# A change to a kernel

A Trainium2 kernel in Tile. Each change is traced through the code before it is run; then its result is given, and at the end why.

## The inputs

From the reference program:

~~~python
D_MODEL = 1024
BATCH = 1
SEQ = 512
DEPTH = 2
N_HEADS = 4
HEAD_DIM = 64
BR_WIDTH = N_HEADS * HEAD_DIM
N_BRANCH = 5
N_MEM = 256
ROPE_THETA = 10000.0
EPS = 1e-6
Q_BLOCK = 128
DSA_TOPK_MAX = 256
IDX_HEADS = 4
IDX_DIM = 32
KV_LATENT = 128
NSA_KV_DIM = 64
CMP_LEN = 32
CMP_STRIDE = 16
CMP_HIDDEN = 128
SLC_BLOCK = 64
SLC_TOPN = 16
WINDOW = 512
FORCE_SCORE = 1e4
N_IN = sum(n for _, n in IN_LAYOUT)
kernel_name = 'gated_parallel_hybrid_trunk'
_drawn_inputs = setup_inputs
def setup_inputs(seed: int = 0) -> dict:
    key = jax.random.key(seed)
    ks = jax.random.split(key, 24)
    f32 = jnp.float32
    def nrm(k, shape, fan_in):
        return jax.random.normal(k, shape, f32) * fan_in ** -0.5
    def gain(k, shape):
        return 1.0 + 0.02 * jax.random.normal(k, shape, f32)
    return {
        'x': jax.random.normal(ks[0], (BATCH, SEQ, D_MODEL), f32),
        'mem': jax.random.normal(ks[1], (BATCH, N_MEM, D_MODEL), f32),
        'positions': jnp.broadcast_to(jnp.arange(SEQ, dtype=jnp.int32), (BATCH, SEQ)),
        'norm_g': gain(ks[2], (DEPTH, D_MODEL)),
        'w_in': nrm(ks[3], (DEPTH, D_MODEL, N_IN), D_MODEL),
        'kv_norm': gain(ks[4], (DEPTH, KV_LATENT)),
        'w_uk': nrm(ks[5], (DEPTH, KV_LATENT, BR_WIDTH), KV_LATENT),
        'w_uv': nrm(ks[6], (DEPTH, KV_LATENT, BR_WIDTH), KV_LATENT),
        'fox_bias': jnp.linspace(1.0, 4.0, N_HEADS, dtype=f32)[None, :] + 0.1 * jax.random.normal(ks[7], (DEPTH, N_HEADS), f32),
        'nsa_pe_k': 0.1 * jax.random.normal(ks[8], (DEPTH, CMP_LEN, NSA_KV_DIM), f32),
        'nsa_pe_v': 0.1 * jax.random.normal(ks[9], (DEPTH, CMP_LEN, NSA_KV_DIM), f32),
        'nsa_wc1_k': nrm(ks[10], (DEPTH, CMP_LEN * NSA_KV_DIM, CMP_HIDDEN), CMP_LEN * NSA_KV_DIM),
        'nsa_wc2_k': nrm(ks[11], (DEPTH, CMP_HIDDEN, NSA_KV_DIM), CMP_HIDDEN),
        'nsa_wc1_v': nrm(ks[12], (DEPTH, CMP_LEN * NSA_KV_DIM, CMP_HIDDEN), CMP_LEN * NSA_KV_DIM),
        'nsa_wc2_v': nrm(ks[13], (DEPTH, CMP_HIDDEN, NSA_KV_DIM), CMP_HIDDEN),
        'mem_norm': gain(ks[14], (DEPTH, D_MODEL)),
        'w_mem_kv': nrm(ks[15], (DEPTH, D_MODEL, 2 * BR_WIDTH), D_MODEL),
        'w_branch': nrm(ks[16], (DEPTH, N_BRANCH, BR_WIDTH, D_MODEL), BR_WIDTH),
        'w_out': nrm(ks[17], (DEPTH, D_MODEL, D_MODEL), D_MODEL),
        'final_norm': gain(ks[18], (D_MODEL,)),
    }
def setup_inputs(seed=0):
    import zlib
    import numpy as np
    out = dict(_drawn_inputs(seed))
    spreads = {}
    factors = {'norm_g': 3.679,
     'kv_norm': 8.0,
     'nsa_pe_k': 8.0,
     'nsa_pe_v': 4.06,
     'mem_norm': 8.0,
     'final_norm': 2.911}
    for name, (base, spread) in spreads.items():
        noise = np.random.default_rng([zlib.crc32(name.encode()), seed]).standard_normal(out[name].shape)
        drawn = base * np.exp(spread * noise) if base else spread * noise
        out[name] = jnp.asarray(drawn.astype(out[name].dtype))
    for name, factor in factors.items():
        out[name] = (out[name] * factor).astype(out[name].dtype)
    return out
~~~

## The kernel

This version passes the check below. Parts that the changes do not touch are left out, as marked.

~~~python
from contextlib import ExitStack, nullcontext
from types import SimpleNamespace
import numpy as np
import concourse.bass as bass
import concourse.tile as tile
from concourse import mybir
from concourse._compat import with_exitstack
F32 = mybir.dt.float32
F32R = mybir.dt.float32r
BF16 = mybir.dt.bfloat16
I32 = mybir.dt.int32
AF = mybir.ActivationFunctionType
OP = mybir.AluOpType
AX = mybir.AxisListType
PSUM = bass.MemoryType.PSUM
L = 2
D = 1024
T = 512
KT = 8
NB = 4
NM = 256
EPS = 1e-6
NEG = -1e30
REPL = -3e38
NST = 23
IN_LAYOUT = (
    ('dsa_q', 256), ('dsa_ckv', 128), ('idx_q', 128), ('idx_k', 32), ('idx_w', 4), ('dsa_z', 256),
    ('fox_q', 256), ('fox_k', 256), ('fox_v', 256), ('fox_f', 4), ('fox_z', 256),
    ('sb_q', 256), ('sb_k', 256), ('sb_v', 256), ('sb_z', 256),
    ('nsa_q', 256), ('nsa_kc', 64), ('nsa_vc', 64), ('nsa_ks', 64), ('nsa_vs', 64),
    ('nsa_kw', 64), ('nsa_vw', 64), ('nsa_g', 12), ('nsa_z', 256),
    ('mem_q', 256), ('mem_z', 256), ('merge', 5120),
)
OFF = {}
# ... lines 35 to 38 left out
FOXF, IDX_W, GATES = 96, 100, 104
def _tiles():
    t = {}
    a = np.arange
    def c(name, idx):
        return OFF[name] + np.asarray(idx)
# ... lines 45 to 61 left out
    for p in range(2):
        for n in ('sb_q', 'sb_k', 'sb_v', 'fox_q', 'fox_k', 'fox_v', 'mem_q', 'dsa_q', 'nsa_q', 'dsa_z', 'fox_z', 'sb_z', 'nsa_z', 'mem_z'):
            t[n, p] = c(n, 128 * p + a(128))
    for n in range(5):
        for m in range(8):
            t['merge', n, m] = c('merge', n * 1024 + m * 128 + a(128))
    return t
PAIRS = [('v2', 'iq'), ('k1', 'k2')]
PAIRS += [(('sb_q', 0), ('sb_k', 0)), (('sb_q', 1), ('sb_k', 1))]
PAIRS += [('ckv', 'v1'), (('dsa_q', 0), ('dsa_q', 1)), (('nsa_q', 0), ('nsa_q', 1))]
PAIRS += [(('fox_q', 0), ('fox_k', 0)), (('fox_q', 1), ('fox_k', 1)), (('mem_q', 0), ('mem_q', 1))]
PAIRS += [((z, 0), (z, 1)) for z in ('dsa_z', 'fox_z', 'sb_z', 'nsa_z', 'mem_z')]
PAIRS += [(('merge', n, 2 * m), ('merge', n, 2 * m + 1)) for n in range(5) for m in range(4)]
VTOK = ['sb_v', 'fox_v']
CH = {}
# ... lines 77 to 82 left out
NCH = len(CH)
V_NG, V_MG, V_KV, V_FB, V_PK, V_PV, V_L = 0, 8, 16, 17, 18, 34, 50
V_FIN = 2 * V_L
V_INV, V_OQ, V_OK, V_BD = (V_FIN + i for i in range(8, 12))
V_N = V_BD + 12
# ... lines 88 to 96 left out
        def cols(idx):
            o = np.zeros((KT, 128, 128), f)
            ok = idx >= 0
            o[:, :, ok] = w3[:, :, idx[ok]]
            return o.transpose(1, 0, 2)
# ... lines 102 to 165 left out
def trunk(ctx: ExitStack, tc: tile.TileContext, xt, memt, pos, wall, small, vec, ca, cb, out, dbg=None):
    nc = tc.nc
    dep_info = mybir.DependencyInfo(mybir.DependencyClass.NoSync, mybir.DependencyReason.DATA)
    def after(ins, *earlier):
        for e in earlier:
            if e is not None:
                tc.add_manual_dep(ins.ins, e.ins.name, dep_info, reason="issue order")
    def pool(name, bufs=1, **kw):
        return ctx.enter_context(tc.tile_pool(name=name, bufs=bufs, **kw))
    const = pool("const")
    big = pool("big")
    wts = pool("wts")
# ... lines 178 to 180 left out
    ps = pool("ps", space=PSUM)
    dr = pool("dr", space=bass.MemoryType.DRAM)
    def slot(name, dt=F32, shape=(128, 512)):
        return st.tile(list(shape), dt, name=name, tag="st")
    def bank(name, tag, shape=(128, 512)):
        return ps.tile(list(shape), F32, name=name, tag=tag, bufs={"pj": 3, "S": 2, "T": 3}[tag])
    xs = big.tile([128, KT, T], F32, name="x0", tag="xa")
    posi = slot("posi", I32)
    VEC = const.tile([128, V_N], F32, name="VEC")
# ... lines 190 to 194 left out
    CA = const.tile([128, 896], F32, name="CA")
    nc.sync.dma_start(CA, ca)
    ident = CA[:, 0:128]
    MB = CA[:, 128:640]
# ... lines 199 to 201 left out
    def vcol(c, n=1):
        return VEC[:, c:c + n]
    ones1 = const.tile([128, 1], F32, name="ones1")
    nc.vector.memset(ones1, 1.0)
    identb = const.tile([128, 128], BF16, name="identb")
    sbm = const.tile([128, 256], BF16, name="sbm")
    ntri = const.tile([128, 128], F32R, name="ntri")
    nones = const.tile([128, 128], F32R, name="nones")
    def cast_constants():
        cbs = st.tile([128, 512], F32, name="cbs", tag="st")
        nc.sync.dma_start(cbs, cb[:, 0:512])
        nc.scalar.activation(identb, ident, AF.Copy)
        nc.scalar.activation(sbm, cbs[:, 0:256], AF.Copy)
        nc.scalar.activation(ntri, cbs[:, 256:384], AF.Copy)
        nc.scalar.activation(nones, cbs[:, 384:512], AF.Copy)
    def mm(out_, lhsT, rhs, start, stop, **kw):
        return nc.tensor.matmul(out_, lhsT, rhs, start=start, stop=stop, **kw)
    def mm3(out_, whi, wlo, rhi, rlo, start, stop):
        mm(out_, whi, rhi, start, False)
        mm(out_, whi, rlo, False, False)
        return mm(out_, wlo, rhi, False, stop)
    def split(raw, hi, lo, scale=None):
        if scale is None:
            nc.scalar.activation(hi, raw, AF.Copy)
            nc.vector.tensor_sub(lo, raw, hi.bitcast(F32))
        else:
            nc.scalar.activation(hi, raw, AF.Copy, scale=scale)
            nc.vector.scalar_tensor_tensor(lo, raw, scale, hi.bitcast(F32), op0=OP.mult, op1=OP.subtract)
    def load(l, key, half):
        with early():
            r = wts.tile([128, 1024], F32, name="wraw", tag="raw", bufs=2)
            nc.sync.dma_start(r, wall[l, CH[key], :, 1024 * half:1024 * half + 1024])
        return r
    def wload(l, key, half):
        r = load(l, key, half)
        with early():
            hi = wts.tile([128, 1024], F32R, name="whi", tag="whi", bufs=3)
            lo = wts.tile([128, 1024], F32R, name="wlo", tag="wlo", bufs=3)
            split(r, hi, lo)
        return hi, lo
    prio = [3000]
    def early():
        return tc.high_priority(offset=prio[0]) if prio[0] else nullcontext()
    def rsqrt4(ss, n, cols):
        v = sm.tile([128, 4], F32, name="rs_v")[:, :cols]
        nc.vector.tensor_scalar(v, ss, 1.0 / n, EPS, op0=OP.mult, op1=OP.add)
        a = sm.tile([128, 4], I32, name="rs_a")[:, :cols]
        nc.vector.tensor_scalar(a, v.bitcast(I32), 1, None, op0=OP.logical_shift_right)
        b = sm.tile([128, 4], I32, name="rs_b")[:, :cols]
        nc.vector.tensor_scalar(b, a, -1.0, 1597463007.0, op0=OP.mult, op1=OP.add)
        y = b.bitcast(F32)
        for _ in range(3):
            t1 = sm.tile([128, 4], F32, name="rs_t")[:, :cols]
            nc.vector.scalar_tensor_tensor(t1, y, -0.5, y, op0=OP.mult, op1=OP.mult)
            t2 = sm.tile([128, 4], F32, name="rs_u")[:, :cols]
            nc.vector.tensor_mul(t2, t1, v)
            y2 = sm.tile([128, 4], F32, name="rs_y")[:, :cols]
            nc.vector.scalar_tensor_tensor(y2, t2, 1.5, y, op0=OP.add, op1=OP.mult)
            y = y2
        return y
    def rowb(cols_ap, n):
        p = bank("rowb", "T")
        for i in range(n):
            nc.tensor.transpose(p[:, 128 * i:128 * i + 128], cols_ap[:, i:i + 1].to_broadcast([128, 128]), ident)
        return p
    def sumsq(tiles, n):
        p = bank("ssq", "T")[:, :4]
        last = None
        for k, sq in enumerate(tiles):
            for i in range(n):
                m = mm(p[:, i:i + 1], sq[:, 128 * i:128 * i + 128], ones1, last is None, k == len(tiles) - 1, skip_group_check=True)
                after(m, last)
                last = m
        return p[:, :n]
    def squares(xs):
        a = None
        for x in xs:
            s = slot("sq")[:, :x.shape[1]]
            nc.scalar.activation(s, x, AF.Square)
            if a is None:
                a = s
            else:
                nc.vector.tensor_add(a, a, s)
        return a
    def rows_sb(p, n, name):
        r = slot(name)[:, :n]
        nc.scalar.activation(r, p[:, :n], AF.Copy)
        return r
    def rotary_tables():
        posf = slot("posf")
        nc.vector.tensor_copy(posf, posi)
        TWO_PI = 6.283185307179586
# ... lines 294 to 296 left out
        MAGIC = 12582912.0
# ... lines 298 to 308 left out
        tabs.cosQ = const.tile([128, T], F32, name="cosQ")
        tabs.sinQ = const.tile([128, T], F32, name="sinQ")
        tabs.rot = dr.tile([128, 2, T], F32, name="rot")
# ... lines 312 to 315 left out
    def memory_rows():
        rmem = const.tile([128, NM], F32, name="rmem")
        memp = [slot("memx", shape=(128, 2, NM)) for _ in range(4)]
        for j in range(4):
            nc.sync.dma_start(memp[j], memt[:, 2 * j:2 * j + 2])
        y = rsqrt4(sumsq([squares([memp[k // 2][:, k % 2] for k in range(KT)])], 2), D, 2)
        nc.scalar.activation(rmem, rowb(y, 2)[:, :NM], AF.Copy)
        tabs.rmem = rmem
        yield
    state = {"tanh": [], "ln": [], "set": None, "set2": None, "lnphase": False}
    def lnexp(*a, **k):
        i = nc.scalar.activation(*a, **k)
        after(i, state["set"])
        state["ln"].append(i)
        return i
    def tanh(*a, **k):
        i = nc.scalar.activation(*a, **k)
        after(i, state["set2"])
        state["tanh"].append(i)
        return i
    def ln_phase():
        s1 = nc.scalar.preload_act_table_set("natural_log_exp_and_others")
        after(s1, *state["tanh"])
        state.update(tanh=[], ln=[], set=s1, set2=None, lnphase=True)
    def tanh_phase():
        s2 = nc.scalar.preload_act_table_set("exp_and_others")
        after(s2, *state["ln"])
        state.update(set2=s2, lnphase=False)
    def gate(o, x):
        if state["lnphase"]:
            lnexp(o, x, AF.Exp, scale=-1.0)
            lnexp(o, o, AF.Ln, bias=ones1)
            lnexp(o, o, AF.Exp, scale=-1.0)
            return 2.0, OP.mult
        tanh(o, x, AF.Tanh, scale=0.5)
        return 1.0, OP.add
    def gated(out_, x, y):
        g = wk.tile([128, T], F32, name="G", tag="G", bufs=3)[:x.shape[0], :x.shape[1]]
        c, op = gate(g, x)
        nc.vector.scalar_tensor_tensor(out_, g, c, y, op0=op, op1=OP.mult)
    def rope(p):
        sw = slot("sw")
        for r in range(0, 128, 64):
            a, b = slice(r, r + 32), slice(r + 32, r + 64)
            nc.scalar.activation(sw[a], p[b], AF.Copy)
            nc.scalar.activation(sw[b], p[a], AF.Copy)
        t1 = slot("rt1")
        nc.vector.tensor_mul(t1, p, tabs.cosQ)
        nc.vector.tensor_mul(sw, sw, tabs.sinQ)
        nc.vector.tensor_add(t1, t1, sw)
        return t1
    def rope_index(x, r, cosI, sinI):
        p = bank("sw_p", "T")[r]
        mm(p, perm[r, r], x[r], True, True)
        t1 = slot("rt1")
        t2 = slot("rt2")
        nc.vector.tensor_mul(t1[r], x[r], cosI[r])
        nc.vector.tensor_mul(t2[r], p, sinI[r])
        nc.vector.tensor_add(t1[r], t1[r], t2[r])
        return t1
    f32 = lambda ap: ap.bitcast(F32)
    lower, upper = slice(0, 64), slice(64, 128)
    def low(o, raw, hi, scale):
        if scale is None:
            nc.vector.tensor_sub(o, raw, f32(hi))
        else:
            nc.vector.scalar_tensor_tensor(o, raw, scale, f32(hi), op0=OP.mult, op1=OP.subtract)
    def q_stack(r, scale=0.125):
        res = []
        for a, b in ((lower, upper), (upper, lower)):
            s = slot("Qs", F32R)
            nc.scalar.activation(s[a], r[a], AF.Copy, scale=scale)
            low(s[b], r[a], s[a], scale)
            res.append(s)
        return res
    def k_stack(r, outs, kl):
        for s, a, b in ((outs[0], lower, upper), (outs[1], upper, lower)):
            nc.scalar.activation(s[a], r[a], AF.Copy)
            nc.scalar.activation(s[b], r[a], AF.Copy)
            low(kl[a], r[a], s[a], None)
    def shared_k(r, a):
        b = upper if a is lower else lower
        s = slot("Ks", F32R)
        kl = slot("Kl", F32R)
        nc.scalar.activation(s[a], r[a], AF.Copy)
        nc.scalar.activation(s[b], r[a], AF.Copy)
        low(kl[a], r[a], s[a], None)
        low(kl[b], r[a], s[a], None)
        return s, kl
    def hl(raw, scale=None, n=T):
        hi = slot("hi", F32R)[:, :n]
        lo = slot("lo", F32R)[:, :n]
        split(raw, hi, lo, scale)
        return hi, lo
    def qk(out_, Q, Ks, Kl, e, qs, ks, stop=True):
        r = slice(64 * e, 64 * e + 64)
        a = mm(out_, Q[:, qs], Ks[:, ks], True, False)
        b = mm(out_, Q[r, qs], Kl[r, ks], False, stop)
        return a, b
    def proj(w, hh, n=T):
        whi, wlo = w
        p = bank("pj", "pj")[:, :n]
        for k in range(KT):
            mm3(p, whi[:, 128 * k:128 * k + 128], wlo[:, 128 * k:128 * k + 128], hh[0][:, k], hh[1][:, k], k == 0, k == KT - 1)
        return p
    def proj_tok(l, key, hh, ntok, o):
        w = [wload(l, key, 0), wload(l, key, 1)]
        for t in range(ntok):
            p = bank("pj", "pj")[:, :256]
            for k in range(KT):
                hi, lo = w[k // 4]
                c = slice(256 * (k % 4), 256 * (k % 4) + 256)
                ts = slice(128 * t, 128 * t + 128)
                mm(p, hh[0][:, k, ts], hi[:, c], k == 0, False)
                mm(p, hh[1][:, k, ts], hi[:, c], False, False)
                mm(p, hh[0][:, k, ts], lo[:, c], False, k == KT - 1)
            evac(o[:, t], p)
            yield
    cnt = [0]
    def evac(o, i):
        cnt[0] += 1
        if cnt[0] % 2:
            nc.scalar.activation(o, i, AF.Copy)
        else:
            nc.vector.tensor_copy(o, i)
    def softmax_p(S, n, mask, sums):
        P = wk.tile([128, T], F32, name="P", tag="P", bufs=3)[:, :n]
        nm = sm.tile([128, 1], F32, name="nm", bufs=6)
        nc.vector.tensor_tensor_reduce(P, S, mask, -1.0, 3e38, OP.add, OP.min, nm)
        nc.scalar.activation(P, P, AF.Exp, bias=nm, scale=-1.0, accum_out=sums)
        return P
    def transposed(P, nblk):
        pt = bank("pt", "T")
        for j in range(nblk):
            nc.tensor.transpose(pt[:, 128 * j:128 * j + 128], P[:, 128 * j:128 * j + 128], ident)
        o = wk.tile([128, T], F32, name="PT", tag="PT", bufs=3)[:, :128 * nblk]
        evac(o, pt[:, :128 * nblk])
        return o
    def pv(Y, pr, e, V, PT, nblk, last):
        for j in range(nblk):
            m = mm(Y[64 * e:64 * e + 64, pr], V(j), PT[:, 128 * j:128 * j + 128], j == 0, j == nblk - 1)
            if j == 0 and last.get(e) is not None:
                after(m, last[e])
        last[e] = m
    def causal_block(i, heads, sums, mask, V, res):
        n = 128 * (i + 1)
        Y, last = None, {}
        for h in range(4):
            S = bank("S", "S")
            heads(h, i, S[:, :max(n, 256)], slice(128 * i, 128 * i + 128), slice(0, max(n, 256)))
            P = softmax_p(S[:, :n], n, mask, sums[:, h:h + 1])
            PT = transposed(P, i + 1)
            if Y is None:
                Y = bank("Y", "T", (128, 2, 128))
# ... lines 470 to 473 left out
    def inv_sums(sums, n):
        r = sm.tile([128, 16], F32, name="rsum", bufs=3)[:, :n]
        nc.vector.tensor_scalar(r, sums, 1e-30, None, op0=OP.max)
        nc.vector.reciprocal(r, r)
        return r
    def head_rows(r, gate=None):
        rb_ = sm.tile([128, 4, 64], F32, name="rb_", bufs=1)
        rr = r[:, :, None].to_broadcast([128, 4, 64])
        if gate is None:
            nc.scalar.activation(rb_, rr, AF.Copy)
        else:
            nc.vector.tensor_mul(rb_, rr, gate[:, :, None].to_broadcast([128, 4, 64]))
        p = bank("hr", "T", (128, 2, 128))
        for pr in range(2):
            nc.tensor.transpose(p[:, pr], rb_[:, 2 * pr:2 * pr + 2].rearrange("p h d -> p (h d)"), ident)
        return p
    def finish_y(y, i, Yhl):
        c = slice(128 * i, 128 * i + 128)
        split(y, Yhl[0][:, :, c], Yhl[1][:, :, c])
    def y_tiles():
        a = wk.tile([128, 2, T], F32R, name="yhi", tag="yhi", bufs=2)
        b = wk.tile([128, 2, T], F32R, name="ylo", tag="ylo", bufs=2)
        return a, b
    def yt(name, bufs=2):
        return sm.tile([128, 2, 128], F32, name=name, bufs=bufs)
    def gated_y(i, Y, r, Z, Yhl):
        rows = head_rows(r)
        g = yt("g")
        nc.vector.tensor_mul(g, rows, Z[:, :, 128 * i:128 * i + 128])
        y = yt("y")
        nc.vector.tensor_mul(y, Y, g)
        finish_y(y, i, Yhl)
    xspill = dr.tile([128, KT, T], F32, name="xspill")
    tabs = SimpleNamespace()
    def run(gen):
        for _ in gen:
            pass
    def weave(*gens):
        live = [[0.0, 1.0 / n, k, g] for k, (g, n) in enumerate(gens)]
        while live:
            w = min(live, key=lambda x: (x[0], x[2]))
            w[0] += w[1]
            if next(w[3], "end") == "end":
                live.remove(w)
    def chain(*gens):
        for g in gens:
            yield from g
    def layer(l, xs, ssq):
        vo = l * V_L
        lv = SimpleNamespace()
        def norm():
            lv.wsm = wk.tile([128, 704], F32, name="wsm", tag="wsm", bufs=1)
            nc.sync.dma_start(lv.wsm, small[l])
            rb = rows_sb(rowb(rsqrt4(ssq, D, 4), 4), T, "rb")
            h_hi = big.tile([128, KT, T], F32R, name="h_hi", tag="hhi")
            h_lo = big.tile([128, KT, T], F32R, name="h_lo", tag="hlo")
            for k in range(KT):
                hr = slot("hr")
                nc.vector.scalar_tensor_tensor(hr, xs[:, k], vcol(vo + V_NG + k), rb, op0=OP.mult, op1=OP.mult)
                split(hr, h_hi[:, k], h_lo[:, k])
            lv.hh = (h_hi, h_lo)
        def pj(key, half=0):
            return proj(wload(l, key, half), lv.hh)
        def silu2(key, res):
            Z = wk.tile([128, 2, T], F32, name="Z", tag="Z", bufs=2)
            res.append(Z)
            for p in range(2):
                z = pj((key, 0), p)
                gated(Z[:, p], z, z)
                yield
        def merge(b, Yhl, first=False, last=False):
            for half in range(2):
                wb = wload(l, f'wb{b}', half)
                for m in range(4 * half, 4 * half + 4):
                    gp = pj(('merge', b, 2 * (m // 2)), m % 2)
                    G = wk.tile([128, T], F32, name="G", tag="G", bufs=3)
                    gc, gop = gate(G, gp)
                    p = bank("pj", "pj")
                    for k in range(2):
                        c = slice(512 * k + 128 * (m % 4), 512 * k + 128 * (m % 4) + 128)
                        mm3(p, wb[0][:, c], wb[1][:, c], Yhl[0][:, k], Yhl[1][:, k], k == 0, k == 1)
                    acc = lv.acc[:, m]
                    if first:
                        nc.vector.scalar_tensor_tensor(acc, G, gc, p, op0=gop, op1=OP.mult)
                    else:
                        pr = wk.tile([128, T], F32, name="prod", tag="prod", bufs=2)
                        nc.vector.scalar_tensor_tensor(pr, G, gc, p, op0=gop, op1=OP.mult)
                        nc.vector.tensor_add(acc, acc, pr)
                    if last:
                        g = slot("g_hi", F32R), slot("g_lo", F32R)
                        split(acc, *g)
                        lv.g.append(g)
                    yield
        def small_proj():
# ... lines 568 to 570 left out
            for k, o in enumerate((cosI, sinI)):
                nc.sync.dma_start(o, bass.AP(tensor=rot.tensor, offset=rot[0:1, k].offset, ap=[[0, 4], [64 * T, 2], [4 * T, 16], [1, T]]))
            p = pj('v2')
            lv.v2 = slot("v2")
            nc.scalar.activation(lv.v2, p, AF.Copy)
            yield
            iq = slot("iq")
            nc.scalar.activation(iq, pj('v2', 1), AF.Copy)
            lv.smt = sm.tile([128, NB, 32], F32, name="smt", bufs=1)
            pt = bank("smt_p", "T")
            for i in range(NB):
                nc.tensor.transpose(pt[:, 32 * i:32 * i + 32], lv.v2[fr, 128 * i:128 * i + 128], ident[fr, fr])
            nc.vector.tensor_copy(lv.smt, pt[:, :128].rearrange("p (i c) -> p i c", c=32))
            lv.wI = sm.tile([128, NB, 4], F32, name="wI", bufs=1)
# ... lines 585 to 594 left out
            nc.scalar.activation(khi[r], kr[r], AF.Copy)
            for c in (64, 96):
                nc.vector.tensor_sub(Ki[c:c + 32], kr[r], f32(khi[r]))
            qr = rope_index(iq, slice(0, 128), cosI, sinI)
            qhi = slot("qhi", F32R)
            nc.scalar.activation(qhi, qr, AF.Copy)
            yield
            a = {i: wk.tile([128, 128 * (i + 1)], F32, name=f"score{i}", tag=f"score{i}", bufs=1) for i in range(1, NB)}
            for h in range(4):
                Qi = slot("Qi", F32R)
                r = slice(32 * h, 32 * h + 32)
                for c in (0, 64):
                    nc.scalar.activation(Qi[c:c + 32], qr[r], AF.Copy)
                    nc.vector.tensor_sub(Qi[c + 32:c + 64], qr[r], f32(qhi[r]))
                for i in range(1, NB):
                    n = 128 * (i + 1)
                    S = bank("S", "S")[:, :n]
                    mm(S, Qi[:, 128 * i:128 * i + 128], Ki[:, 0:n], True, True)
                    if h == 0:
                        nc.vector.tensor_scalar(a[i], S, 0.0, lv.wI[:, i, 0:1], op0=OP.max, op1=OP.mult)
                    else:
                        R = wk.tile([128, T], F32, name="R", tag="P", bufs=3)[:, :n]
                        nc.scalar.activation(R, S, AF.Relu)
                        nc.vector.scalar_tensor_tensor(a[i], R, lv.wI[:, i, h:h + 1], a[i], op0=OP.mult, op1=OP.add)
                yield
            for i in range(1, NB):
                nc.vector.tensor_add(a[i][:, 128 * i:], a[i][:, 128 * i:], tri)
            lv.work = a
            lv.sel_mask = [tri]
        fr = slice(96, 128)
        def forget_gates():
            u = slot("fu")
            nc.vector.tensor_scalar(u[fr], lv.v2[fr], VEC[fr, vo + V_FB:vo + V_FB + 1], None, op0=OP.add)
            fe = slot("fe")
            nc.scalar.activation(fe[fr], u[fr], AF.Abs)
            lnexp(fe[fr], fe[fr], AF.Exp, scale=-1.0)
            lnexp(fe[fr], fe[fr], AF.Ln, bias=ones1[fr])
            nc.vector.scalar_tensor_tensor(u[fr], u[fr], 0.0, fe[fr], op0=OP.min, op1=OP.subtract)
            nc.vector.memset(fe[fr], 1.0)
            nc.vector.tensor_tensor_scan(lv.v2[fr], fe[fr], u[fr], 0.0, OP.mult, OP.add)
        def forget_rows():
            chi = slot("chi", F32R)
            clo = slot("clo", F32R)
            split(lv.v2[fr], chi[fr], clo[fr])
            cbt = slot("cbt")
            nc.sync.dma_start(cbt[fr], cb[fr, 512:1024])
            sel = slot("sel", F32R)
            nc.scalar.activation(sel[fr], cbt[fr], AF.Copy)
            lv.FE = []
            for k, oc in ((0, V_OQ), (2, V_OK)):
                p = bank("fox_e", "pj")
                mm(p, sel[fr, 128 * k:128 * k + 128], chi[fr], True, False)
                mm(p, sel[fr, 128 * k + 128:128 * k + 256], clo[fr], False, True)
                e_ = slot("FE", F32R)
                nc.vector.tensor_scalar(e_, p, vcol(oc), None, op0=OP.add)
                lv.FE.append(e_)
        def topk():
            for r in range(16):
                for i in range(1, NB):
                    m8 = sm.tile([128, 8], F32, name="m8", bufs=4)
                    nc.vector.max(m8, lv.work[i])
                    nc.vector.match_replace(lv.work[i], m8, lv.work[i], REPL)
                    yield
            for i in range(1, NB):
                nc.vector.tensor_scalar(lv.work[i], lv.work[i], -2e38, NEG, op0=OP.is_ge, op1=OP.mult)
                lv.sel_mask.append(lv.work[i])
                yield
        def qk_pair(qkey, pr, Q, K, Kl):
            Q += q_stack(pj((qkey, pr)))
            yield
            p = pj((qkey, pr), 1)
            kk = [slot("Ks", F32R) for _ in range(3)]
            k_stack(p, kk, kk[2])
            K += kk[:2]
            Kl.append(kk[2])
            yield
        def sb_pair(pr):
            yield from qk_pair('sb_q', pr, lv.QC, lv.KC, lv.KlC)
        def sb_v():
            lv.VC = wk.tile([128, NB, 256], F32, name="VC", tag="v", bufs=1)
            yield from proj_tok(l, 'sb_v', lv.hh, NB, lv.VC)
        def sb_attn(pr):
            SPW = [512, 384, 256, 256]
            if pr == 0:
                sp = big.tile([128, 6, T], F32R, name="sp", tag="xa")
                lv.SP = [[sp[:, 2 * min(j, 2) + s, 256 * (j == 3):256 * (j == 3) + SPW[j]] for s in range(2)] for j in range(4)]
                for s in range(2):
                    nc.vector.memset(f32(lv.SP[3][s][:, 0:128]), 0.0)
            SP = lv.SP
            Y = None
            for e in range(2):
                h = 2 * pr + e
                r = slice(64 * e, 64 * e + 64)
                for j in (3, 2, 1, 0):
                    n = SPW[j]
                    q0 = T - n
                    w = T - 128 * j
                    z = bank("sbz", "S" if j % 2 else "T")[:, :n]
                    ks = slice(128 * j, 128 * j + 128)
                    mm(z, lv.KC[h][:, ks], lv.QC[h][:, q0:], True, False)
                    mm(z, lv.KlC[pr][r, ks], lv.QC[h][r, q0:], False, False)
                    mw = n - w + 128
                    mm(z[:, :mw], identb, sbm[:, 256 - mw:], False, True)
                    zw = z[:, n - w:]
                    t = wk.tile([128, T], F32, name="sp_t", tag="P", bufs=3)[:, :w]
                    nc.scalar.activation(t, zw, AF.Abs)
                    lnexp(t, t, AF.Exp, scale=-1.0)
                    lnexp(t, t, AF.Ln, bias=ones1)
                    nc.vector.scalar_tensor_tensor(t, zw, 0.0, t, op0=OP.max, op1=OP.add)
                    shi, slo = (x[:, n - w:] for x in SP[j])
                    nc.vector.tensor_copy(shi, t)
                    nc.vector.tensor_sub(slo, t, f32(shi))
                    for jj in range(3, j - 1, -1):
                        nn = SPW[jj]
                        lhs = ntri if jj == j else nones
                        for s in range(2):
                            mm(z[:, n - nn:], lhs, SP[jj][s], False, jj == j and s == 1,
                               skip_group_check=True)
                    a = wk.tile([128, T], F32, name="sb_a", tag="PT", bufs=3)[:, :w]
                    lnexp(a, zw, AF.Exp)
                    if Y is None:
                        Y = bank("Yc", "T")
                    mm(Y[64 * e:64 * e + 64, 128 * j:], lv.VC[:, j, 64 * h:64 * h + 64], a, j == 3, j == 0, skip_group_check=True)
                    yield
            if pr == 0:
                lv.YC = y_tiles()
            y = slot("yC")
            nc.vector.tensor_mul(y, Y, lv.ZC[0][:, pr])
            split(y, lv.YC[0][:, pr], lv.YC[1][:, pr])
        def dsa_proj():
            p = pj('ckv')
            ck = slot("ck")
            nc.scalar.activation(ck, p, AF.Copy)
            csq = slot("csq")
            nc.scalar.activation(csq, ck, AF.Square)
            yield
            y = rsqrt4(sumsq([csq], 4), 128, 4)
            lv.QA, lv.KA, lv.KlA = [], [], []
            for pr in range(2):
                lv.QA += q_stack(rope(pj(('dsa_q', 0), pr)))
                yield
            rows = rowb(y, 4)
            nc.vector.scalar_tensor_tensor(ck, ck, vcol(vo + V_KV), rows, op0=OP.mult, op1=OP.mult)
            ch, cl = hl(ck)
            yield
            uhi = wts.tile([128, 512], F32R, name="uhi", tag="whi", bufs=3)
            ulo = wts.tile([128, 512], F32R, name="ulo", tag="wlo", bufs=3)
            split(lv.wsm[:, 0:512], uhi, ulo)
            for pr in range(2):
                p = bank("pj", "pj")
                c = slice(128 * pr, 128 * pr + 128)
                mm3(p, uhi[:, c], ulo[:, c], ch, cl, True, True)
                kk = [slot("Ks", F32R) for _ in range(3)]
                k_stack(rope(p), kk, kk[2])
                lv.KA += kk[:2]
                lv.KlA.append(kk[2])
            lv.VA = wk.tile([128, NB, 256], F32, name="VA", tag="v", bufs=1)
            for t in range(NB):
                p = bank("pj", "pj")[:, :256]
                ts = slice(128 * t, 128 * t + 128)
                mm(p, ch[:, ts], uhi[:, 256:], True, False)
                mm(p, cl[:, ts], uhi[:, 256:], False, False)
                mm(p, ch[:, ts], ulo[:, 256:], False, True)
                evac(lv.VA[:, t], p)
            yield
        def dsa_attn():
            lv.YA = y_tiles()
            for i in range(NB):
                sums = sm.tile([128, 4], F32, name="sumsA", bufs=3)
                res = []
                yield from causal_block(i, lambda h, i_, o, qs, ks: qk(o, lv.QA[h], lv.KA[h], lv.KlA[h // 2], h % 2, qs, ks), sums,
                                        lv.sel_mask[i], lambda h, j: lv.VA[:, j, 64 * h:64 * h + 64], res)
                gated_y(i, res[0], inv_sums(sums, 4), lv.ZA[0], lv.YA)
            if dbg is not None:
                dump(nc, dbg, l, 0, lv.YA)
        def nsa_proj():
            kr = rope(pj('k1'))
            yield
            XK = slot("XK")
            XV = slot("XV")
            for X, src in ((XK, kr), (XV, lv.v2)):
                nc.scalar.activation(X[0:64], src[0:64], AF.Copy)
                nc.scalar.activation(X[64:128, 0:T - 1], src[0:64, 1:T], AF.Copy)
            lv.KS = shared_k(kr, upper)
            xbs = []
            for X, pc in ((XK, V_PK), (XV, V_PV)):
                xb = slot("xb", shape=(128, 16, 32))
                nc.vector.memset(xb[:, :, 31:32], 0.0)
                src = bass.AP(tensor=X.tensor, offset=X.offset, ap=[X.ap[0], [2, 16], [16, 31]])
                nc.vector.tensor_add(xb[:, :, 0:31], src, vcol(vo + pc, 16)[:, :, None].to_broadcast([128, 16, 31]))
                xbs.append(xb)
            lv.KW = shared_k(rope(pj('k1', 1)), lower)
            yield
            p = pj('ckv', 1)
            vraw = slot("vraw")
            nc.scalar.activation(vraw, p, AF.Copy)
            hid = bank("hid", "pj")[0:64, :128]
            for c, key in enumerate(('wc1k', 'wc1v')):
                for half in range(2):
                    r = load(l, key, half)
                    for m in range(8):
                        mm(hid[32 * c:32 * c + 32], xbs[c][:, 8 * half + m], r[:, 128 * m:128 * m + 128],
                           half == 0 and m == 0, half == 1 and m == 7)
            ht = sm.tile([64, 128], F32, name="ht", bufs=1)
            gated(ht, hid, hid)
            yield
            pt = bank("vt", "T")
            for j in range(NB):
                nc.tensor.transpose(pt[:, 128 * j:128 * j + 128], vraw[:, 128 * j:128 * j + 128], ident)
            lv.VSW = slot("VSW")
            nc.vector.tensor_copy(lv.VSW, pt)
            qr = [rope(pj(('nsa_q', 0)))]
            lv.QD = q_stack(qr[0])
            yield
            hp = bank("hidT", "T")[:, :64]
            nc.tensor.transpose(hp, ht, ident[0:64, 0:64])
            hT = sm.tile([128, 32 * 5], F32, name="hT", bufs=1)
            nc.scalar.activation(hT[:, 0:32], hp[:, 0:32], AF.Copy, scale=0.5)
            nc.vector.tensor_scalar(hT[:, 32:160].rearrange("p (r n) -> p r n", n=32), hp[:, None, 32:64].to_broadcast([128, 4, 32]),
                                    0.5, None, op0=OP.mult)
            qr.append(rope(pj(('nsa_q', 0), 1)))
            lv.QD += q_stack(qr[1])
            yield
            kcb = []
            kp = bank("kcp", "T")[:, :32]
            mm(kp, lv.wsm[:, 512:640], hT[:, 0:32], True, True)
            for pr in range(2):
                kb = sm.tile([128, 4, 32], F32, name=f"kcb{pr}", bufs=1)
                nc.vector.scalar_tensor_tensor(kb, kp[:, None, :].to_broadcast([128, 4, 32]), 0.125,
                                               vcol(V_BD + 4 + 4 * pr, 4)[:, :, None].to_broadcast([128, 4, 32]), op0=OP.mult, op1=OP.mult)
                kcb.append(kb.rearrange("p a b -> p (a b)"))
            vp = bank("vcp", "T")[:, :64]
            mm(vp, hT[:, 32:160], lv.wsm[:, 640:704], True, True)
            vcb = sm.tile([128, 4, 64], F32, name="vcb", bufs=1)
            nc.vector.tensor_mul(vcb, vp[:, None, :].to_broadcast([128, 4, 64]), vcol(V_BD, 4)[:, :, None].to_broadcast([128, 4, 64]))
            Sc = bank("Sc", "S")
            for pr in range(2):
                mm(Sc, kcb[pr], qr[pr], pr == 0, pr == 1)
            ST = slot("ST")
            evac(ST, Sc)
            yield
            Sp = bank("Sp", "S", (128, NB, 4, 32))
            for i in range(NB):
                nc.tensor.transpose(Sp[:, i], ST[:, 128 * i:128 * i + 128], ident)
            lc = slot("lc", shape=(128, NB, 4, 32))
            nc.vector.tensor_add(lc, Sp, cmpM.rearrange("p (i n) -> p i n", n=32)[:, :, None, :].to_broadcast([128, NB, 4, 32]))
            mx = sm.tile([128, 16], F32, name="mx", bufs=1)
            lcf = lc.rearrange("p i h n -> p (i h) n")
            nc.vector.tensor_reduce(mx, lcf, AX.X, OP.max)
            nc.vector.tensor_scalar(mx, mx, -1e25, None, op0=OP.max)
            nc.vector.tensor_sub(lcf, lcf, mx[:, :, None].to_broadcast([128, 16, 32]))
            nc.scalar.activation(lcf, lcf, AF.Exp)
            csum = sm.tile([128, 16], F32, name="csum", bufs=1)
            nc.vector.tensor_reduce(csum, lcf, AX.X, OP.add)
            rc = inv_sums(csum, 16)
            lv.gt = sm.tile([128, NB, 12], F32, name="gt", bufs=1)
            gc, gop = gate(lv.gt, lv.smt[:, :, GATES - 96:GATES - 84])
            nc.vector.tensor_scalar(lv.gt, lv.gt, gc, 0.5, op0=gop, op1=OP.mult)
            rg = sm.tile([128, NB, 4], F32, name="rg", bufs=1)
            nc.vector.tensor_mul(rg, rc.rearrange("p (i h) -> p i h", h=4), lv.gt[:, :, 0:4])
            nc.vector.tensor_mul(lcf, lcf, rg.rearrange("p i h -> p (i h)")[:, :, None].to_broadcast([128, 16, 32]))
            yield
            pc_ = bank("pcT", "T")
            for i in range(NB):
                nc.tensor.transpose(pc_[:, 128 * i:128 * i + 128], lc[:, i].rearrange("p h n -> p (h n)"), ident)
            PC = slot("PC")
            evac(PC, pc_)
            lv.PC, lv.vcb = PC, vcb.rearrange("p h d -> p (h d)")
            yield
        def nsa_attn():
            lv.YD = y_tiles()
            for i in range(NB):
                parts = []
                for b, (Kk, vo_) in enumerate(((lv.KS, 0), (lv.KW, 64))):
                    sums = sm.tile([128, 4], F32, name="sumsD", bufs=4)
                    res = []
                    yield from causal_block(i, lambda h, i_, o, qs, ks: qk(o, lv.QD[h], Kk[0], Kk[1], h % 2, qs, ks), sums,
                                            MB[:, 384 - 128 * i:], lambda h, j: lv.VSW[:, 128 * j + vo_:128 * j + vo_ + 64], res)
                    rows = head_rows(inv_sums(sums, 4), lv.gt[:, i, 4 + 4 * b:8 + 4 * b])
                    rs_ = yt("rs_", 1)
                    nc.scalar.activation(rs_, rows, AF.Copy)
                    o_ = yt("od")
                    nc.vector.tensor_mul(o_, res[0], rs_)
                    parts.append(o_)
                c = slice(128 * i, 128 * i + 128)
                oc = bank("oc", "T", (128, 2, 128))
                for pr in range(2):
                    mm(oc[:, pr], lv.vcb[:, 128 * pr:128 * pr + 128], lv.PC[:, c], True, True)
                nc.vector.tensor_add(parts[0], parts[0], parts[1])
                nc.vector.tensor_add(parts[0], parts[0], oc)
                y = yt("y")
                nc.vector.tensor_mul(y, parts[0], lv.ZD[0][:, :, c])
                finish_y(y, i, lv.YD)
            if dbg is not None:
                dump(nc, dbg, l, 3, lv.YD)
        def fox_proj():
            lv.QB, lv.KB, lv.KlB = [], [], []
            for pr in range(2):
                yield from qk_pair('fox_q', pr, lv.QB, lv.KB, lv.KlB)
            lv.VB = wk.tile([128, NB, 256], F32, name="VB", tag="v", bufs=1)
            yield from proj_tok(l, 'fox_v', lv.hh, NB, lv.VB)
            forget_rows()
        def fox_s(h, i, o, qs, ks):
            qk(o, lv.QB[h], lv.KB[h], lv.KlB[h // 2], h % 2, qs, ks, stop=False)
            mm(o, lv.FE[0][32 * h:32 * h + 4, qs], lv.FE[1][32 * h:32 * h + 4, ks], False, True)
        def fox_attn():
            lv.YB = y_tiles()
            for i in range(NB):
                sums = sm.tile([128, 4], F32, name="sumsB", bufs=3)
                res = []
                yield from causal_block(i, fox_s, sums, MB[:, 384 - 128 * i:], lambda h, j: lv.VB[:, j, 64 * h:64 * h + 64], res)
                gated_y(i, res[0], inv_sums(sums, 4), lv.ZB[0], lv.YB)
            if dbg is not None:
                dump(nc, dbg, l, 1, lv.YB)
        def mem_proj():
            m = [y_tiles() for _ in range(2)]
            mh = [[m[k // 4][c].rearrange("p a (b n) -> p (a b) n", n=NM)[:, k % 4] for k in range(KT)] for c in range(2)]
            for j in range(2):
                mx_ = wts.tile([128, 4, NM], F32, name="mraw", tag="raw", bufs=2)
                nc.sync.dma_start(mx_, memt[:, 4 * j:4 * j + 4])
                for i in range(4):
                    k = 4 * j + i
                    nc.vector.scalar_tensor_tensor(mx_[:, i], mx_[:, i], vcol(vo + V_MG + k), tabs.rmem, op0=OP.mult, op1=OP.mult)
                    split(mx_[:, i], mh[0][k], mh[1][k])
            class Rows:
                def __init__(self, t):
                    self.t = t
                def __getitem__(self, key):
                    return self.t[key[1]] if len(key) == 2 else self.t[key[1]][:, key[2]]
            mh = [Rows(t) for t in mh]
            lv.KE = []
            KlE = slot("KlE", F32R, (128, 2, NM))
            lv.KlE = [KlE[:, 0], KlE[:, 1]]
            for pr in range(2):
                p = proj(wload(l, 'memk', pr), mh, NM)
                ke = slot("KE", F32R, (128, 2, NM))
                k_stack(p, (ke[:, 0], ke[:, 1]), KlE[:, pr])
                lv.KE += [ke[:, 0], ke[:, 1]]
                yield
            lv.VE = slot("VE", shape=(128, 2, 256))
            yield from proj_tok(l, 'memv', mh, 2, lv.VE)
        def memq_proj():
            lv.QE = []
            for pr in range(2):
                lv.QE += q_stack(pj(('mem_q', 0), pr))
                yield
        def mem_attn():
            lv.YE = y_tiles()
            for i in range(NB):
                sums = sm.tile([128, 4], F32, name="sumsE", bufs=3)
                Y = None
                qs = slice(128 * i, 128 * i + 128)
                last = {}
                for pr in range(2):
                    P = wk.tile([128, T], F32, name="P", tag="P", bufs=3)
                    for e in range(2):
                        h = 2 * pr + e
                        S = bank("S", "S")[:, :NM]
                        qk(S, lv.QE[h], lv.KE[h], lv.KlE[pr], e, qs, slice(0, NM))
                        nm = sm.tile([128, 1], F32, name="nm", bufs=6)
                        nc.vector.tensor_reduce(nm, S, AX.X, OP.max, negate=True)
                        nc.scalar.activation(P[:, NM * e:NM * e + NM], S, AF.Exp, bias=nm, accum_out=sums[:, h:h + 1])
                    PT = transposed(P, 4)
                    if Y is None:
                        Y = bank("Y", "T", (128, 2, 128))
                    for e in range(2):
                        h = 2 * pr + e
                        pv(Y, pr, e, lambda j: lv.VE[:, j, 64 * h:64 * h + 64], PT[:, NM * e:NM * e + NM], 2, last)
                    if pr == 0:
                        yield
                gated_y(i, Y, inv_sums(sums, 4), lv.ZE[0], lv.YE)
                yield
            if dbg is not None:
                dump(nc, dbg, l, 4, lv.YE)
        def out_proj():
            class Rows:
                def __init__(self, part):
                    self.part = part
                def __getitem__(self, key):
                    return lv.g[key[1]][self.part]
            gg = (Rows(0), Rows(1))
            xn = big.tile([128, KT, T], F32, name="xn", tag="xa")
            def tiles():
                for m in range(KT):
                    xo = slot("xo")
                    nc.sync.dma_start(xo, (xt if l == 0 else xspill)[:, m])
                    p = proj(wload(l, f'wo{m // 2}', m % 2), gg)
                    nc.vector.scalar_tensor_tensor(xn[:, m], p, 0.25, xo, op0=OP.mult, op1=OP.add)
                    if l + 1 < L:
                        nc.sync.dma_start(xspill[:, m], xn[:, m])
                    yield xn[:, m]
            return xn, sumsq([squares(tiles())], 4)
        lv.ZA, lv.ZB, lv.ZC, lv.ZD, lv.ZE, lv.g = [], [], [], [], [], []
        lv.QC, lv.KC, lv.KlC = [], [], []
        prio[0] = 3000 if l else 0
        if l:
            run(mem_proj())
        norm()
        prio[0] = 3000 if l else 0
        if l == 0:
            weave((chain(sb_pair(0), sb_v()), 6), (chain(tabg, memory_rows()), 4))
            cast_constants()
            prio[0] = 3000
        else:
            run(chain(sb_pair(0), sb_v()))
        ln_phase()
        ixp = small_proj()
        weave((sb_attn(0), 8), (chain(silu2('sb_z', lv.ZC), mem_proj() if l == 0 else (), take(ixp, 2), sb_pair(1)), 12 if l == 0 else 6))
        tk = topk()
        nsa = nsa_proj()
        weave((sb_attn(1), 8), (chain(memq_proj(), ixp, silu2('mem_z', lv.ZE), take(nsa, 2)), 12))
        tanh_phase()
        lv.acc = big.tile([128, KT, T], F32, name="acc", tag="xa")
        weave((mem_attn(), 8), (chain(merge(2, lv.YC, first=True), nsa, silu2('nsa_z', lv.ZD)), 17), (take(tk, 18), 18))
        weave((nsa_attn(), 32), (chain(merge(4, lv.YE), dsa_proj(), silu2('dsa_z', lv.ZA)), 15), (tk, 36))
        weave((dsa_attn(), 16), (chain(merge(3, lv.YD), fox_proj(), silu2('fox_z', lv.ZB)), 18))
        weave((fox_attn(), 16), (merge(0, lv.YA), 8))
        run(merge(1, lv.YB, last=True))
        return out_proj()
    def take(gen, n):
        for _ in range(n):
            yield next(gen)
    def lazy(f):
        yield from f()
    tabg = rotary_tables()
    run(take(tabg, 2))
    ssq = sumsq([squares([xs[:, k] for k in range(KT)])], 4)
    for l in range(L):
        xs, ssq = layer(l, xs, ssq)
    rb = rows_sb(rowb(rsqrt4(ssq, D, 4), 4), T, "rb")
    for k in range(KT):
        o = slot("o")
        nc.vector.scalar_tensor_tensor(o, xs[:, k], vcol(V_FIN + k), rb, op0=OP.mult, op1=OP.mult)
        nc.sync.dma_start(out[:, k], o)
def dump(nc, dbg, l, n, Yhl):
    nc.sync.dma_start(dbg[l, n, 0], Yhl[0].bitcast(F32))
    nc.sync.dma_start(dbg[l, n, 1], Yhl[1].bitcast(F32))
_INS = ['xt', 'memt', 'pos', 'wall', 'small', 'vec', 'ca', 'cb']
def kernel(**inputs):
    import concourse.bacc as _bacc
    from concourse.bass_utils import run_bass_kernel_spmd as _run
    nc = _bacc.Bacc("TRN2", target_bir_lowering=False, num_devices=1)
    laid = _layout(**{k: np.asarray(v) for k, v in inputs.items()})
    arrays, args = {}, []
    for name in _INS:
        a = laid[name]
        arrays[f"in_{name}_dram"] = a
        args.append(nc.dram_tensor(f"in_{name}_dram", a.shape, mybir.dt.from_np(a.dtype), kind="ExternalInput").ap())
    o = nc.dram_tensor("out_0_dram", (128, KT, T), F32, kind="ExternalOutput").ap()
    with tile.TileContext(nc) as tc:
        trunk(tc, *args, o)
    r = _run(nc, [arrays], core_ids=[0])
    got = np.asarray(r.results[0]["out_0_dram"])
    return np.ascontiguousarray(got.transpose(1, 0, 2).reshape(D, T).T[None])
~~~

## The check

Each version is built for the chip and then run in the instruction-level simulator with its race detector on. The run must end, and the outputs must be finite and agree with the reference within bounds. A version can fail by a data race, a semaphore race, a deadlock, NaN or inf, wrong values, a read of memory that it has not written, or a refusal by the build. The simulator fills memory that was never written with NaN and refuses most reads of bytes that still belong to an earlier tile. Tile gives a tile its slot at its first write; tiles of one tag take their slots in the order in which the code first writes them, while other ready work may be reordered; a deadlock over slots is found when the kernel is built. The race detector takes semaphore waits and drains, with what follows from them, as order. Queue order serves between TensorE's matmuls and transposes, except in the row-tile case below; on another engine it does not order a compute instruction's write after an earlier compute instruction's read, whatever the distance. It also counts as data races, when nothing orders them, two engines on one PSUM bank and 32-partition quadrant, reads included; two matmuls from different row tiles of one tiling mode into one bank and quadrant; and two Pool instructions in which different Q7 cores both read or both write the same 16 partitions, the cores being counted from each operand's start partition. A wait on an engine's compute instruction covers its earlier compute instructions. Most reads of SBUF or PSUM bytes last written under another tensor's name are refused, padding included.

## Change 1, to the kernel above

~~~diff
--- before.py
+++ after.py
@@ -730,13 +730,15 @@
             yield
             y = rsqrt4(sumsq([csq], 4), 128, 4)
             lv.QA, lv.KA, lv.KlA = [], [], []
-            for pr in range(2):
-                lv.QA += q_stack(rope(pj(('dsa_q', 0), pr)))
-                yield
+            lv.QA += q_stack(rope(pj(('dsa_q', 0))))
             rows = rowb(y, 4)
             nc.vector.scalar_tensor_tensor(ck, ck, vcol(vo + V_KV), rows, op0=OP.mult, op1=OP.mult)
             ch, cl = hl(ck)
             yield
+            lv.QA += q_stack(rope(pj(('dsa_q', 0), 1)))
+            yield
+            za = silu2('dsa_z', lv.ZA)
+            yield next(za)
             uhi = wts.tile([128, 512], F32R, name="uhi", tag="whi", bufs=3)
             ulo = wts.tile([128, 512], F32R, name="ulo", tag="wlo", bufs=3)
             split(lv.wsm[:, 0:512], uhi, ulo)
@@ -757,6 +759,7 @@
                 mm(p, ch[:, ts], ulo[:, 256:], False, True)
                 evac(lv.VA[:, t], p)
             yield
+            yield next(za)
         def dsa_attn():
             lv.YA = y_tiles()
             for i in range(NB):
@@ -892,7 +895,8 @@
             for pr in range(2):
                 yield from qk_pair('fox_q', pr, lv.QB, lv.KB, lv.KlB)
             lv.VB = wk.tile([128, NB, 256], F32, name="VB", tag="v", bufs=1)
-            yield from proj_tok(l, 'fox_v', lv.hh, NB, lv.VB)
+            run(proj_tok(l, 'fox_v', lv.hh, NB, lv.VB))
+            yield
             forget_rows()
         def fox_s(h, i, o, qs, ks):
             qk(o, lv.QB[h], lv.KB[h], lv.KlB[h // 2], h % 2, qs, ks, stop=False)
@@ -1005,9 +1009,9 @@
         weave((sb_attn(1), 8), (chain(memq_proj(), ixp, silu2('mem_z', lv.ZE), take(nsa, 2)), 12))
         tanh_phase()
         lv.acc = big.tile([128, KT, T], F32, name="acc", tag="xa")
-        weave((mem_attn(), 8), (chain(merge(2, lv.YC, first=True), nsa, silu2('nsa_z', lv.ZD)), 17), (take(tk, 18), 18))
-        weave((nsa_attn(), 32), (chain(merge(4, lv.YE), dsa_proj(), silu2('dsa_z', lv.ZA)), 15), (tk, 36))
-        weave((dsa_attn(), 16), (chain(merge(3, lv.YD), fox_proj(), silu2('fox_z', lv.ZB)), 18))
+        weave((mem_attn(), 8), (merge(2, lv.YC, first=True), 8), (chain(nsa, silu2('nsa_z', lv.ZD)), 9), (take(tk, 18), 18))
+        weave((nsa_attn(), 32), (merge(4, lv.YE), 8), (dsa_proj(), 7), (tk, 36))
+        weave((dsa_attn(), 16), (merge(3, lv.YD), 8), (chain(fox_proj(), silu2('fox_z', lv.ZB)), 7))
         weave((fox_attn(), 16), (merge(0, lv.YA), 8))
         run(merge(1, lv.YB, last=True))
         return out_proj()
~~~

### Trace

1. Hunks, in order.
 - `dsa_proj`, first hunk: the two `dsa_q` projections are separated; `rowb`, the `ck` scaling and `hl(ck)` now sit between them. Half of `silu2('dsa_z', lv.ZA)` runs before `uhi`. Tags st, pj, T, whi/wlo, G, Z.
 - `dsa_proj`, end: `yield next(za)` after the VA segment. Tags whi/wlo, pj, G.
 - `fox_proj`: `proj_tok` runs without yields, then one yield, then `forget_rows()`. Tags whi, pj, v.
 - Phase weaves: `merge(2)`, `merge(4)` and `merge(3)` become separate generators beside `nsa`, `dsa_proj` and `fox_proj`; `silu2('dsa_z')` leaves its chain.

2. Python control flow first. `silu2` yields after p=0 and after p=1, so two `next(za)` calls run both halves and no StopIteration escapes. `res.append(Z)` happens in the first call, so `lv.ZA[0]` exists when `dsa_attn` starts in the next weave. Each call yields None, which `weave` does not confuse with "end". `weave` runs every generator to its end, so its numbers only pace. `take(nsa, 2)` leaves `nsa` suspended; `chain(nsa, ...)` resumes it with six yields left, then two of `silu2`.

3. Is `y` of `rsqrt4` still intact at `rowb(y, 4)`? Before, two yields lay between them; now one `q_stack(rope(...))` and no yield. Nothing else in that phase calls `rsqrt4`. `rowb` needs `y` and a T bank; the in-place scaling of `ck` releases that bank and takes no new slot. The second `dsa_q` projection is independent of `ck`, so the values do not depend on the swap.

4. Does whi/wlo (3 slots each) deadlock now that `merge` holds `wb` across yields with other loads in between? Phase 2, first trip: `wb` takes one slot and the `merge` key another, released by `proj`. A `dsa_proj` segment in between loads `ckv` or `dsa_q`: one tile, consumed before its yield. Middle: `uhi` is first written and last read (VA loop, t=3) in one segment, with no `wload` inside it; live are `wb` and `uhi`, two of three. The `za` segments need one tile each. Last: at half=1 the old `wb` has had all its readers emitted. No segment exceeds three.

5. `proj_tok` holds two tiles in `w`. With `wb` that makes three. Had it kept its four yields, merge's `pj(('merge', ...))` would ask for a fourth while `w` still had later readers. `run(proj_tok(...))` emits all readers before the next generator moves, so the live count in code order is exactly 3: legal, with nothing to spare. The wlo count is the same.

6. VB has `tag="v", bufs=1`, so its first write waits for VA's last read, and `dsa_attn` may emit that later in the code. Can that make a cycle? Stalled behind it: up to three pj banks, the two `w` tiles, and later `merge(3)` and `silu2` work needing pj or whi. `dsa_attn` itself asks for S, T, P, PT, sm tiles and yhi/ylo in its printed lines; the S and T requests of this phase come only from it. YA takes the yhi slot of YE, whose reader `merge(4)` ended one phase earlier, so YA does not need `merge(3)`. `dsa_attn` can finish, release VA, and let `evac` proceed. The stall costs time but forms no cycle. The inner lines of `causal_block` are partly left out and are not relied on for more.

7. The st tag, 23 slots. Phase 2 baseline: QD 4, KS 2, KW 2, VSW, PC and v2, making 11. New order: ck and csq, then sw, rt1 and two Qs; hi and lo; second sw, rt1 and two Qs: 11+2+2+4 = 19 once ck is done. At the K loop, pr=0: 11+4+2+1+3 = 21 with sw gone. At pr=1: 11+4+2+3+1+3 = 24, one over. Is that a cycle? The last `kk` tile waits; `ch` and `cl` are released by the V matmuls, which need `uhi`, pj banks and VA (VC's readers are finished) and no st slot. The pj bank of pr=1 is released by `rope` before `k_stack`. `nsa_attn` needs no st slot in its printed lines either and frees ten on ending. The wait resolves, and the sequence from `uhi` on is as before.

8. Phase 1, st: `nsa` now starts beside `mem_attn` at once. Memory tiles: QE 4, KE 2, KlE and VE, making 8; v2 1; KS and KW 4: 13. With VSW, qr 2 and QD 4 that is 20, plus sw 21; ST comes after sw is gone, 21. Earlier, xbs 2 and vraw give 16. All fit. `merge(2)` uses no st tile, since `last` is False. Phase 3 has the same st sequence as before, for the same reason; any wait of `forget_rows` is met by the end of `dsa_attn`.

9. PSUM banks. T has three: an attention Y is live across yields, while `nsa` holds at most kp and vp inside one segment, making three. In phase 2 `rowb` or `sumsq` adds one to Y. In pj, `hid` is filled and consumed by `gated` within its segment; `merge` frees `gp` at the gate. S: Sc and Sp are evacuated in the segments that fill them, into st slots that step 8 shows available. G (3) and prod (2) are never held across a yield.

10. Z, two slots: ZC's last reader is `sb_attn(1)`, so ZD may take its place while ZE serves `mem_attn`. ZA replaces ZE in phase 2, after `mem_attn` was emitted; ZB replaces ZD in phase 3, after `nsa_attn`. The early ZA moves within its phase only. Reads of ZA cover both halves, each written by `gated`.

11. Accumulation and table sets: each `lv.acc[:, m]` is still written by `merge(2)` before `merge(4)`, (3), (0), (1), weaves apart. All moved gates stay after `tanh_phase()` and before the next `ln_phase()`, so `gate` picks the same branch. No new operand kind or shape appears; the matmuls of one bank keep their order. On the PSUM side, the Trainium skill's page on PSUM says `first_mm` clears bits over a whole bank and its written quadrants; interleaved groups sit in separate bank tiles, so none is cleared by another's start.

12. Weighing: the riskiest points are whi at exactly three and VB waiting for VA. The first is closed by `run(proj_tok(l, 'fox_v', lv.hh, NB, lv.VB))`, the second by the independence of `dsa_attn` from pj, whi and `merge(3)`. No race arises from the moves, since every dependence goes through tracked tiles. The forecast is a pass, with a slot deadlock as the remaining risk.

Verdict before the run: it passes the check (chance of passing: 87 in 100).

### Result

The version passed the check.

## Why change 1 passed

A near version deadlocked:

~~~text
DeadlockException: Deadlock detected!
Tile wraw_4676 (needed by I-4677, InstDMACopy from kernel.py::233) is waiting for a slot of tag 'raw' of pool 'wts' (bufs=2); all of that tag's slots are held by wraw_4430, wraw_4557.
Tile whi_4432 (needed by I-4434, InstActivation from kernel.py::225) is waiting for a slot of tag 'whi' (without tag= or offset=, a tile's tag is its name) of pool 'wts' (bufs=3); all of that tag's slots are held by whi_4342, whi_4348, whi_4426.
Tile S_4996 (needed by I-4997, InstMatmult from kernel.py::218) is waiting for a slot of tag 'S' (without tag= or offset=, a tile's tag is its name) of pool 'ps' (bufs=2); all of that tag's slots are held by S_4920, S_4983.
[cut]
~~~

From that version to this one:

~~~diff
--- before.py
+++ after.py
@@ -896,5 +896,6 @@
                 yield from qk_pair('fox_q', pr, lv.QB, lv.KB, lv.KlB)
             lv.VB = wk.tile([128, NB, 256], F32, name="VB", tag="v", bufs=1)
-            yield from proj_tok(l, 'fox_v', lv.hh, NB, lv.VB)
+            run(proj_tok(l, 'fox_v', lv.hh, NB, lv.VB))
+            yield
             forget_rows()
         def fox_s(h, i, o, qs, ks):
@@ -1011,5 +1012,5 @@
         weave((mem_attn(), 8), (merge(2, lv.YC, first=True), 8), (chain(nsa, silu2('nsa_z', lv.ZD)), 9), (take(tk, 18), 18))
         weave((nsa_attn(), 32), (merge(4, lv.YE), 8), (dsa_proj(), 7), (tk, 36))
-        weave((dsa_attn(), 16), (merge(3, lv.YD), 8), (chain(fox_proj(), silu2('fox_z', lv.ZB)), 10))
+        weave((dsa_attn(), 16), (merge(3, lv.YD), 8), (chain(fox_proj(), silu2('fox_z', lv.ZB)), 7))
         weave((fox_attn(), 16), (merge(0, lv.YA), 8))
         run(merge(1, lv.YB, last=True))
~~~

The risk sits in tag "whi" (`bufs=3`). In `merge`, `wb = wload(...)` is held across the yields of a half, because each `m` reads `wb[0]` and `wb[1]`. In `proj_tok`, `w = [wload(l, key, 0), wload(l, key, 1)]` holds two more until the last token block. That is three, the whole tag. With yields inside `proj_tok`, a separate `merge(3)` generator gets its turn in between, and its `pj(('merge', ...))` asks for a fourth tile, written in code before later readers of the three. Tile serves a tag in code order, and here the later `proj_tok` blocks, which read `w`, write `pj` banks that come behind `merge`'s `gp` bank in that order, while `gp` needs the waiting tile.

`run(proj_tok(l, 'fox_v', lv.hh, NB, lv.VB))` places every reader of `w` before any other generator moves, so the next request in code follows the release of two tiles.

The near version differs only in this line, the added `yield` and the weave count 10 against 7. Its message shows `whi_4432` waiting while "all of that tag's slots are held by whi_4342, whi_4348, whi_4426", with "raw" and "S" blocked too. That the three holders are one `wb` and the two of `w` is likely; the message does not name their writers. The slot rule comes from the code and the message.

On a chip. No chip run of this version is shown, and a pass in the simulator leaves that open.

The trace in hindsight. Steps 4 and 5 decided it: at most three whi tiles, and the yields of `proj_tok` named as what would have made a fourth.

Step 9 holds on "Sc and Sp are evacuated in the segments that fill them, into st slots": `evac(ST, Sc)` and `nc.vector.tensor_add(lc, Sp, ...)` write the st tiles `ST` and `lc` before the next yield. Its count for tag "T" does not list the bank that `transposed` takes for `pt`, but that bank is evacuated inside the same call, so it is not held across a yield and adds nothing to what `nsa` meets.

Steps 6 and 7 rested partly on the left-out lines of `causal_block`. The result settles the doubts over VB waiting for VA and over a 24th st tile: neither makes a cycle.

To carry over. When a chained generator is split into its own woven one, count per tag the tiles each generator holds across its yields, plus the next request any other generator can make; compare the sum with `bufs`.
